# A change to a kernel

A Trainium2 kernel in raw Bass. Each change is traced through the code before it is run; then its result is given, and at the end why.

## The inputs

From the reference program:

~~~python
D_MODEL = 1024
BATCH = 1
SEQ = 512
DEPTH = 1
CHUNK = 64
CONV_CH = D_MODEL
CONV_WIDTH = 31
SG_WIDTH = D_MODEL
SG_HEADS = 8
SG_HEAD_DIM = SG_WIDTH // SG_HEADS
SG_BLOCK = 128
N_GROUPS = 4
EXPERTS_PER_GROUP = 8
N_EXPERTS = N_GROUPS * EXPERTS_PER_GROUP
TOP_K = 2
D_EXPERT = D_MODEL // 2
EXPERT_BLOCK = 256
IN_COLS = 2 * CONV_CH + 2 * SG_WIDTH + 2 * D_MODEL
EPS = 1e-6
N_HEADS_A = 8
HEAD_DIM_A = 64
N_IDX_HEADS = 16
IDX_DIM = 64
TOPK_MAX = 256
N_HEADS_B = 8
QK_NOPE_DIM = 64
QK_ROPE_DIM = 32
V_DIM_B = 64
Q_LORA = 384
KV_LORA = 256
D_MIX = N_HEADS_A * HEAD_DIM_A + N_HEADS_B * V_DIM_B
D_FF = 2816
ROPE_THETA = 10000.0
Q_BLOCK = 128
PROJ_SIZES = (
    N_HEADS_A * HEAD_DIM_A,
    HEAD_DIM_A,
    HEAD_DIM_A,
    N_IDX_HEADS * IDX_DIM,
    IDX_DIM,
    N_IDX_HEADS,
    Q_LORA,
    KV_LORA,
    QK_ROPE_DIM,
)
D_PROJ = sum(PROJ_SIZES)
_drawn_inputs = setup_inputs
def setup_inputs(seed=0):
    out = dict(first_inputs(seed))
    for name, value in second_inputs(seed + 1).items():
        if name != "x":
            out[name + "_2"] = value
    return out
def setup_inputs(seed=0):
    import zlib
    import numpy as np
    out = dict(_drawn_inputs(seed))
    spreads = {}
    factors = {'conv_ln_g': 2.897,
     'sg_ln_g': 3.708,
     'sg_ln_b': 3.307,
     'b_sg': 4.55,
     'b_router_group': 3.818,
     'b_router_expert': 4.312,
     'g_q_lat_2': 5.801,
     'g_kv_lat_2': 3.269,
     'g_ffn2_2': 3.158}
    for name, (base, spread) in spreads.items():
        noise = np.random.default_rng([zlib.crc32(name.encode()), seed]).standard_normal(out[name].shape)
        drawn = base * np.exp(spread * noise) if base else spread * noise
        out[name] = __import__('jax').numpy.asarray(drawn.astype(out[name].dtype))
    for name, factor in factors.items():
        out[name] = (out[name] * factor).astype(out[name].dtype)
    return out
~~~

## The kernel

This version passes the check below. Parts that the changes do not touch are left out, as marked.

~~~python
from contextlib import ExitStack
import numpy as np
import concourse.bass as bass
from concourse import mybir
P = 128
T = 512
TT = T // P
D = 1024
KT = D // P
EPS = 1e-6
CONV_W = 31
PAD = CONV_W - 1
HEADS_SG = 8
DVE_CONV = 6
N_OWN = D // P - DVE_CONV
# ... lines 16 to 29 left out
HA, HDA, HI, HB = 8, 64, 16, 8
# ... lines 31 to 43 left out
C_IN, G_IN, N_IN = 0, 0, 12
C_SGO, G_SGO = 48, 12
# ... lines 46 to 55 left out
K_CB = 640
# ... lines 57 to 60 left out
K_SA, K_CBT, K_SB = K_CA + T, K_CA + 2 * T, K_CA + 3 * T
K_N = K_CA + 4 * T
def constants():
# ... lines 64 to 81 left out
    def angles(dim):
        inv = np.float32(10000.0) ** (-np.arange(0, dim, 2, dtype=np.float32) / np.float32(dim))
        return np.arange(T, dtype=np.float32)[None, :] * inv.astype(np.float32)[:, None]
    a = angles(HDA)[p % (HDA // 2)]
    c[:, K_CA:K_CA + T], c[:, K_SA:K_SA + T] = np.cos(a), np.sin(a)
    b = angles(ROPE)[p % (ROPE // 2)]
    rope = ((p >= NOPE) & (p < NOPE + ROPE))[:, None]
    c[:, K_CBT:K_CBT + T] = np.where(rope, np.cos(b), 1)
    c[:, K_SB:K_SB + T] = np.where(rope, np.sin(b), 0)
    return c
def program(nc, A, out):
    with ExitStack() as ctx:
# ... lines 94 to 98 left out
        xT_ = sb("xT", KT * T)
# ... lines 100 to 102 left out
        stat_mean = sb("stat_mean", T)
        stat_std = sb("stat_std", T)
        eps_t = sb("eps", 1)
        eps_col = eps_t[:, 0:1]
        sq_ = sb("sq", 2 * T)
        vec = sb("vec", 432)
        def tiles(t, n=T):
            return t[:, :].rearrange("p (k n) -> p k n", n=n)
        xT, sq = tiles(xT_), tiles(sq_)
# ... lines 112 to 115 left out
        at = {}
        n_vec = 0
        for name, n in (("b_in", 48), ("conv_b", 8), ("conv_ln_g", 8), ("conv_ln_b", 8), ("b_conv_out", 8),
                        ("sg_ln_g", 8), ("sg_ln_b", 8), ("b_sg_out", 8), ("b_out", 8), ("norm_mix_g", 8),
                        ("norm_ffn_g", 8), ("norm_final_g", 8), ("g_ffn1_2", 8), ("g_mix_2", 8), ("g_ffn2_2", 8),
                        ("g_final_2", 8), ("g_q_lat_2", 3), ("g_kv_lat_2", 2)):
            at[name] = (n_vec, n)
            n_vec += n
        n_conv = n_vec
        n_vec += 8 * CONV_W
        assert n_vec <= 424
        conv_w = vec[:, n_conv:n_conv + 8 * CONV_W].rearrange("p (c j) -> p c j", j=CONV_W)
        def gain_of(name):
            o, n = at[name]
            return vec[:, o:o + n]
        def col(name, k):
            o, n = at[name]
            return vec[:, o + k:o + k + 1]
        both_gains = vec[:, 424:432]
# ... lines 135 to 148 left out
        with ExitStack() as c1:
            hhi_ = c1.enter_context(nc.sbuf_tensor("h_hi", [P, KT * T], F32R))
            hlo_ = c1.enter_context(nc.sbuf_tensor("h_lo", [P, KT * T], F32R))
            with nc.sbuf_tensor("arena1", [P, AR], F32) as ar1:
                pass
            with ExitStack() as c2:
                ahi_ = c2.enter_context(nc.sbuf_tensor("act_hi", [P, FT * T], F32R))
                alo_ = c2.enter_context(nc.sbuf_tensor("act_lo", [P, FT * T], F32R))
                gated_ = c2.enter_context(nc.sbuf_tensor("gated", [P, 4 * T], F32))
            with nc.sbuf_tensor("arena3", [P, AR], F32) as ar3:
                pass
        with nc.sbuf_tensor("expert_input", [P, 2 * KT * T], F32) as hx_:
            pass
        hhi, hlo = tiles(hhi_), tiles(hlo_)
# ... lines 163 to 165 left out
        conv = sig
        APW = PAD + T
        a_pad = ar1[:, 4096:4096 + KT * APW].rearrange("p (k n) -> p k n", n=APW)
        vtok = ar1[:, 4096:8192].rearrange("p (t d) -> p t d", d=D)
        v = tiles(ar1[:, 8448:12544])
        hF = v
        u = tiles(ar1[:, 12544:16640])
        wsg_in = ar1[:, 12544:12544 + 1024].rearrange("p (h k) -> p h k", k=P)
        ga = tiles(ar1[:, 16640:20736])
        x_tok = ar1[:, 16640:20736].rearrange("p (t d) -> p t d", d=D)
        vec_rows = ar1[:, 0:256].rearrange("p (r f) -> p r f", f=P)
        tap_rows = ar1[:, 256:1280]
        x_tok2 = ar1[:, 8448:12544].rearrange("p (t d) -> p t d", d=D)
        gb = xT
        wsgT = ar1[:, 20736:21760].rearrange("p (h q) -> p h q", q=P)
# ... lines 181 to 186 stand in the diff
        h2 = tiles(hx_[:, 0:4096])
        h_tok = hx_[:, 4096:8192].rearrange("p (t d) -> p t d", d=D)
        xg = [ar1[:, 24576 + b * 512:24576 + b * 512 + 512] for b in range(2)]
        y_tok = ar1[:, 0:8192].rearrange("p (t j d) -> p t j d", t=TT, j=TOP)
        y_sum = ar1[:, 8192:12288].rearrange("p (t d) -> p t d", d=D)
        xgT = [raw_[:, b * 512:b * 512 + 512].rearrange("p (c m) -> p c m", m=P) for b in range(2)]
        h_sg = [raw_[:, 1024 + b * 256:1280 + b * 256] for b in range(2)]
        heT = [raw_[:, 1536 + b * 256:1792 + b * 256].rearrange("p (c m) -> p c m", m=P) for b in range(2)]
        y_row = [raw_[:, 2048 + b * 512:2560 + b * 512] for b in range(2)]
        psum = ctx.enter_context(nc.psum_tensor("psum", [P, 8, T], F32))
# ... lines 197 to 217 left out
        sq_r = sem("square_ready")
        sq_u = sem("square_summed")
        tot_r = sem("squares_total")
        gain_r = sem("gains_ready")
        std_r = sem("root_ready")
        h_r = sem("normed_ready")
        hi_r = sem("act_hi_ready")
        lo_r = sem("act_lo_ready")
        dchain = sem("dve_step")
        conv_s = sem("conv_step")
        conv_p = sem("conv_step_of_gpsimd")
        conv_m = sem("conv_product_of_gpsimd")
        mm_r = sem("mean_summed")
        mean_r = sem("mean_ready")
        cen_r = sem("centred_ready")
        nrm_r = sem("layer_normed")
        vn_r = sem("v_ready")
        v_t = sem("v_transposed")
        vt_r = sem("v_on_tokens")
        sv_r = sem("spatial_sum_ready")
        s_r = sem("gate_product_ready")
        c_r = sem("conv_act_ready")
        m_r = sem("mix_ready")
        def group_read(eng, g):
            if g >= 0:
                eng.wait_ge(evac[g % 2], g // 2 + 1)
        chain = {"d": 0}
        def dlink(eng, ins):
            chain["d"] += 1
# ... lines 247 to 260 stand in the diff
                eng.matmul(psum[:, b, :], ones, sq[:, cnt["sq_pe"] % 2, :], start=(k == 0),
                           stop=(k == n - 1)).then_inc(sq_u, 1)
                cnt["sq_pe"] += 1
        def root(eng, b, width=D):
            eng.wait_ge(sq_u, cnt["sq_act"])
            eng.activation(stat_std[:, :], psum[:, b, :], ACT.Sqrt, bias=eps_col, scale=1.0 / width).then_inc(std_r, 1)
        def inverse(eng):
            cnt["inverse"] += 1
            eng.wait_ge(std_r, cnt["inverse"])
            dlink(eng, eng.reciprocal(stat_std[:, :], stat_std[:, :]))
        def scale_rows(eng, dst, src, gain, sem_, n=KT):
            for k in range(n):
                eng.scalar_tensor_tensor(out=dst[:, k, :], in0=src[:, k, :], scalar=col(gain, k), in1=stat_std[:, :],
                                         op0=ALU.mult, op1=ALU.mult).then_inc(sem_, 1)
        def high_parts(eng, src, sem_, base, n=KT):
            for k in range(n):
                eng.wait_ge(sem_, base + k + 1)
                eng.activation(hhi[:, k, :], src[:, k, :], ACT.Copy).then_inc(hi_r, 1)
        def low_parts(eng, src, n=KT):
            for k in range(n):
                cnt["hi_dve"] += 1
                eng.wait_ge(hi_r, cnt["hi_dve"])
                eng.tensor_tensor(hlo[:, k, :], src[:, k, :], hhi[:, k, :].bitcast(F32), ALU.subtract).then_inc(lo_r, 1)
        def gained_high(eng, gain, tile_wait):
            for k in range(KT):
                tile_wait(k)
                eng.activation(hhi[:, k, :], xT[:, k, :], ACT.Identity, scale=gain[:, k:k + 1]).then_inc(hi_r, 1)
        def gained_low(eng, gain, ks):
            for k in ks:
                cnt["hi_dve"] += 1
                eng.wait_ge(hi_r, cnt["hi_dve"])
                eng.scalar_tensor_tensor(out=hlo[:, k, :], in0=xT[:, k, :], scalar=gain[:, k:k + 1],
                                         in1=hhi[:, k, :].bitcast(F32), op0=ALU.mult, op1=ALU.subtract).then_inc(lo_r, 1)
        def add_squares(eng, base, acc):
            eng.wait_ge(sq_r, base + 2)
            eng.tensor_tensor(acc, sq[:, 0, :], sq[:, 1, :], ALU.add).then_inc(sq_u, 2)
            for k in range(2, KT):
                eng.wait_ge(sq_r, base + k + 1)
                eng.wait_ge(sq_u, base + k)
                eng.tensor_tensor(acc, acc, sq[:, (base + k) % 2, :], ALU.add).then_inc(sq_u, 1)
        def total_squares(eng, acc, b):
            cnt["sq_pe"] += KT
            eng.wait_ge(sq_u, cnt["sq_pe"])
            eng.matmul(psum[:, b, :], ones, acc, start=True, stop=True).then_inc(tot_r, 1)
        def root_of_total(eng, dst, b):
            cnt["root"] += 1
            eng.wait_ge(tot_r, cnt["root"])
            eng.activation(dst, psum[:, b, :], ACT.Sqrt, bias=eps_col, scale=1.0 / D).then_inc(std_r, 1)
        def load_chunk(eng, c, slot, src, second=None, n2=0):
            if not isinstance(c, int) or c >= RAW:
                eng.wait_ge(w_lo, c - RAW + 1)
            if second is None:
                eng.dma_start(raw[:, slot, :, :], src).then_inc(w_raw[slot], 16)
            else:
                eng.dma_start(raw[:, slot, :, 0:CN // 2], src).then_inc(w_raw[slot], 16)
                eng.dma_start(raw[:, slot, :, CN // 2:CN], second).then_inc(w_raw2[slot], 16)
        def split_hi(eng, c0, k, i=0, step=0, up=None):
            slot = (c0 + k) % RAW
            eng.wait_ge(w_raw[slot], 16 * ((c0 + k) // RAW + 1) + i * (16 * step // RAW))
            if up is not None:
# ... lines 321 to 324 left out
        def split_lo(eng, c0, k, i=0, step=0):
            slot, s = (c0 + k) % RAW, (c0 + k) % SPLIT
            eng.wait_ge(w_hi, c0 + k + 1 + i * step)
            eng.tensor_tensor(wlo[:, s, :, :], raw[:, slot, :, :], whi[:, s, :, :].bitcast(F32),
                              ALU.subtract).then_inc(w_lo, 1)
# ... lines 330 to 333 left out
        def mul_first(eng, c0, g, base):
            group_read(eng, g - 2)
            for k in range(4):
                eng.wait_ge(lo_r, base + 2 * k + 2)
                mul_chunk(eng, c0, k, g, (2 * k, 2 * k + 1), hhi, hlo, k == 0, k == 3)
        def mul_chunk(eng, c0, k, g, kts, xh, xl, first, last, i=0, step=0):
# ... lines 340 to 347 left out
        def mul_group(eng, c0, g, xh, xl, i=0, step=0):
            if step or g >= 2:
                eng.wait_ge(evac[g % 2], g // 2 + i * (step // 8))
            for k in range(4):
                mul_chunk(eng, c0, k, g, (2 * k, 2 * k + 1), xh, xl, k == 0, k == 3, i, step)
        def mul_groups(eng, c0, g0, n, xh, xl):
            pairs = n // 2
            for j in range(2 if g0 < 2 else 0):
                mul_group(eng, c0 + 4 * j, g0 + j, xh, xl)
            lo = 1 if g0 < 2 else 0
            if pairs - lo > 1:
                with eng.Fori(lo, pairs) as i:
                    for j in range(2):
                        mul_group(eng, c0 + 4 * j, g0 + j, xh, xl, i, 8)
            else:
                for q in range(lo, pairs):
                    for j in range(2):
                        mul_group(eng, c0 + 8 * q + 4 * j, g0 + 2 * q + j, xh, xl)
            if n % 2:
                mul_group(eng, c0 + 4 * (n - 1), g0 + n - 1, xh, xl)
        w_in_v = A["w_in"].rearrange("o (k p) n -> p (o k) n", p=P)
        order = [1024, 1536, 0, 512, 3072, 3584, 2048, 2560, 4096, 4608, 5120, 5632]
        def sp_block1(sp):
# ... lines 371 to 376 left out
            for g in range(N_IN):
                for k in range(4):
                    load_chunk(sp, C_IN + 4 * g + k, k, w_in_v[:, 2 * k:2 * k + 2, order[g]:order[g] + CN])
            for c0, name in ((C_SGO, "w_sg_out"), (C_CVO, "w_conv_out"), (C_WO, "w_out")):
# ... lines 381 to 384 left out
                if c0 == C_SGO:
                    sp.wait_ge(vt_r, TT)
                    sp.dma_start(x_tok2, A["x"].rearrange("o (t p) d -> p (o t) d", p=P)).then_inc(x_in, 16)
        def act_vectors(act):
            for name, (o, n) in at.items():
                src = A[name]
                src = src.rearrange("(k p) -> k p", p=P) if len(src.shape) == 1 else \
                    src.rearrange("o (k p) -> (o k) p", p=P)
                act.dma_start(vec_rows[o % P:o % P + n, o // P, :], src).then_inc(vec_in, 16)
            act.dma_start(tap_rows[0:CONV_W, :], A["conv_w"][0]).then_inc(vec_in, 16)
        def pool_block1(pool):
            pool.memset(eps_t[:, :], EPS).then_inc(eps_r, 1)
            pool.memset(a_pad[:, :, 0:PAD], 0.0).then_inc(pad_r, 1)
            pool.memset(wsgT[:, :, :], 0.0).then_inc(pad_r, 1)
            group_read(pool, 3)
            pool.wait_ge(vec_r, 1)
            for n in range(CONV_W * N_OWN):
                j, c = n // N_OWN, DVE_CONV + n % N_OWN
                if j == 0:
                    pool.tensor_scalar(conv[:, c, :], a_pad[:, c, 0:T], conv_w[:, c, 0:1], col("conv_b", c), ALU.mult,
                                       ALU.add).then_inc(conv_p, 1)
                else:
                    pool.wait_ge(conv_m, n - N_OWN + 1)
# ... lines 408 to 413 stand in the diff
                if j == 1 and q == 0:
                    group_read(act, 3)
                if j >= 2:
                    act.wait_ge(conv_p, N_OWN * (j - 1) + q + 1)
                act.activation(conv_tmp[:, q, :], a_pad[:, c, j:j + T], ACT.Identity,
                               scale=conv_w[:, c, j:j + 1]).then_inc(conv_m, 1)
        def transpose_x(pe, src):
            for k in range(KT):
                for t in range(TT):
                    mm = pe.transpose(psum[:, k, t * P:(t + 1) * P], src[:, t, k * P:(k + 1) * P], ident)
                mm.then_inc(x_t, 1)
        def pe_block1(pe):
# ... lines 426 to 428 left out
            pe.wait_ge(vec_in, 16 * (len(at) + 1))
# ... lines 430 to 433 left out
            for c in range(KT):
                o = n_conv + c * CONV_W
                mm = pe.transpose(psum[:, 5, o:o + CONV_W], tap_rows[0:CONV_W, c * P:(c + 1) * P],
                                  ident[0:CONV_W, 0:CONV_W])
            mm.then_inc(vec_t, 1)
            pe.wait_ge(sg_in, 32)
            for h in range(HEADS_SG):
                mm = pe.transpose(psum[:, 6 + h // 4, (h % 4) * P:(h % 4 + 1) * P], wsg_in[:, h, :], ident)
            mm.then_inc(wsg_t, 1)
# ... lines 443 to 460 stand in the diff
                for k in range(KT):
                    mm = pe.transpose(psum[:, 2 * t + k // 4, (k % 4) * P:(k % 4 + 1) * P],
                                      v[:, k, t * P:(t + 1) * P], ident)
                mm.then_inc(v_t, 1)
            pe.wait_ge(vt_r, TT)
            for h in range(HEADS_SG):
                for t in range(TT):
                    mm = pe.matmul(psum[:, h, t * P:(t + 1) * P], vtok[:, t, h * P:(h + 1) * P], wsgT[:, h, :],
# ... lines 469 to 478 stand in the diff
            group_read(pe, G_CVO + 1)
            pe.wait_ge(x_in, 32)
            transpose_x(pe, x_tok2)
            pe.wait_ge(x_r, 2 * KT)
            pe.wait_ge(lo_r, 4 * KT)
            mul_groups(pe, C_WO, G_WO, 2, hhi, hlo)
        kinds = [ACT.Sigmoid] * 2 + [None] * 2 + [ACT.Gelu] * 4 + [ACT.Sigmoid] * 4
        goal = [sig] * 2 + [a_pad] * 2 + [v] * 2 + [u] * 2 + [ga] * 2 + [gb] * 2
        def act_block1(act):
            def read_group(g):
                if kinds[g] is None:
                    return
                act.wait_ge(w_used, C_IN + 4 * g + 4)
                for m in range(4):
# ... lines 493 to 498 stand in the diff
            root(act, 0)
            act.wait_ge(vec_r, 1)
            high_parts(act, hF, h_r, 0)
            tap = 1
            for g in range(N_IN):
                for k in range(4):
                    if k == 2 and g:
# ... lines 506 to 534 stand in the diff
                act.wait_ge(nrm_r, KT + k + 1)
                act.activation(conv[:, k, :], conv[:, k, :], ACT.Silu, bias=col("conv_ln_b", k),
                               scale=col("conv_ln_g", k)).then_inc(c_r, 1)
            for k in range(4, 8):
                split_hi(act, C_SGO, k)
            for k in range(SPLIT):
                split_hi(act, C_CVO, k)
            act.wait_ge(w_used, C_CVO)
            high_parts(act, conv, c_r, 0)
            for k in range(2, 8):
# ... lines 545 to 550 left out
        def dve_block1(dve):
# ... lines 552 to 555 left out
            dve.tensor_copy(vec[:, 0:n_vec], psum[:, 5, 0:n_vec]).then_inc(vec_r, 1)
# ... lines 557 to 561 left out
            inverse(dve)
# ... lines 563 to 565 left out
            def read_glu(g):
                dve.wait_ge(w_used, C_IN + 4 * g + 4)
                if g == 2:
                    group_read(dve, 0)
                    group_read(dve, 1)
                for m in range(4):
                    k = 4 * (g % 2) + m
                    ins = dve.scalar_tensor_tensor(out=a_pad[:, k, PAD:APW], in0=bank(g, m),
                                                   scalar=col("b_in", order[g] // P + m), in1=sig[:, k, :],
                                                   op0=ALU.add, op1=ALU.mult)
                ins.then_inc(evac[g % 2], 1)
            for g in range(4):
                for k in range(4):
                    if k == 2 and g == 3:
                        read_glu(2)
                    split_lo(dve, C_IN + 4 * g, k)
            split_lo(dve, C_IN + 16, 0)
            split_lo(dve, C_IN + 16, 1)
# ... lines 584 to 617 stand in the diff
            group_read(dve, 6)
            group_read(dve, 7)
            dve.wait_ge(sg_in, 32)
            for h in range(HEADS_SG):
                dve.wait_ge(sv_r, h + 1)
                dlink(dve, dve.tensor_tensor(
                    sg_tmp[:, h % 2, :].rearrange("p (t q) -> p t q", q=P),
                    psum[:, h, :].rearrange("p (t q) -> p t q", q=P),
                    bsg[:, h, :].unsqueeze(1).to_broadcast([P, TT, P]), ALU.add))
                dve.tensor_tensor(u[:, h, :], u[:, h, :], sg_tmp[:, h % 2, :], ALU.mult).then_inc(s_r, 1)
            low_parts(dve, u)
            inverse(dve)
            dve.wait_ge(cen_r, 2 * KT)
            for k in range(2, 4):
                split_lo(dve, C_SGO, k)
            for k in range(KT):
                dve.tensor_tensor(conv[:, k, :], conv[:, k, :], stat_std[:, :], ALU.mult).then_inc(nrm_r, 1)
            def read_gated(g, name, gate):
                dve.wait_ge(w_used, 4 * g + 4)
                group_read(dve, 8 if gate is ga else 10)
                group_read(dve, 9 if gate is ga else 11)
                for m in range(4):
                    k = 4 * (g % 2) + m
                    ins = dve.scalar_tensor_tensor(out=gate[:, k, :], in0=bank(g, m), scalar=col(name, k),
                                                   in1=gate[:, k, :], op0=ALU.add, op1=ALU.mult)
                ins.then_inc(evac[g % 2], 1)
            for k in range(4, 8):
                split_lo(dve, C_SGO, k)
            read_gated(G_SGO, "b_sg_out", gb)
            for k in range(SPLIT):
                split_lo(dve, C_CVO, k)
            read_gated(G_SGO + 1, "b_sg_out", gb)
            low_parts(dve, conv)
            for k in range(2, 6):
                split_lo(dve, C_CVO, k)
            read_gated(G_CVO, "b_conv_out", ga)
            for k in range(6, 8):
                split_lo(dve, C_CVO, k)
            for k in range(SPLIT):
                split_lo(dve, C_WO, k)
            read_gated(G_CVO + 1, "b_conv_out", ga)
            group_read(dve, G_CVO)
            group_read(dve, G_CVO + 1)
            for k in range(KT):
                dve.tensor_tensor(ga[:, k, :], ga[:, k, :], gb[:, k, :], ALU.add).then_inc(m_r, 1)
# ... lines 663 to 668 left out
            for g in (G_WO, G_WO + 1):
                for k in range(2, 6) if g == G_WO else range(6, 8):
                    split_lo(dve, C_WO, k)
                dve.wait_ge(w_used, 4 * g + 4)
                for m in range(4):
                    k = 4 * (g % 2) + m
                    ins = dve.scalar_tensor_tensor(out=xT[:, k, :], in0=bank(g, m), scalar=col("b_out", k),
                                                   in1=xT[:, k, :], op0=ALU.add, op1=ALU.add)
# ... lines 677 to 685 left out
        idx_r = sem("moe_index_ready")
        wr_in = sem("router_in")
        h_dram = nc.dram_tensor("normed_rows", (2 * T, HALF), F32, kind="Internal").ap()
        y_dram = nc.dram_tensor("expert_rows", (2 * TOP * T, HALF), F32, kind="Internal").ap()
# ... lines 690 to 702 left out
        g_max, g_sel, g_w, v1, v2, i1, i2, den = (scratch(TT, 1) for _ in range(8))
# ... lines 704 to 707 left out
        hot = [scratch(TT, EXPERTS) for _ in range(TOP)]
        hots, place = scratch(TT, EXPERTS), scratch(TT, EXPERTS)
        w_tok = [scratch(TT, 1) for _ in range(TOP)]
# ... lines 711 to 716 left out
        pass_hot = stat_mean[:, 0:NA * NPS].rearrange("p (a n) -> p a n", n=NPS)
        over = scratch(EXPERTS, T // CAP)
# ... lines 719 to 723 left out
        def load_expert(sp, e, b):
            def rows(name, k):
                src = A[name].rearrange("o e (k p) n -> (o e) p k n", p=P)
                return src[e] if isinstance(e, int) else src[bass.ds(e, 1)].rearrange("o p k n -> p (o k) n")
# ... lines 728 to 738 left out
        def sp_moe(sp):
# ... lines 740 to 742 left out
            sp.wait_ge(lo_r, 4 * KT)
# ... lines 744 to 750 left out
            with sp.Fori(1, EXPERTS // 2) as i:
                for b in range(2):
                    end = sp.value_load(sched[0:1, bass.ds(S_END + 2 * i - 2 + b, 1)], min_val=0, max_val=PASSES)
# ... lines 754 to 760 left out
        def pe_moe(pe):
            sum_squares(pe, 0)
# ... lines 763 to 855 left out
        def act_moe(act):
# ... lines 857 to 881 left out
            with act.Fori(1, PASSES // 2) as i:
                with act.If(i * 2 < total):
                    two(i)
        def dve_moe(dve):
            dve.wait_ge(tables_in, 16)
            dve.tensor_tensor(both_gains, gain_of("norm_final_g"), gain_of("g_ffn1_2"), ALU.mult).then_inc(gain_r, 1)
            inverse(dve)
            group_read(dve, G_WO)
            group_read(dve, G_WO + 1)
# ... lines 891 to 899 left out
            def first_max(vals, n, best, where, one_hot, tmp):
                link(dve.tensor_reduce(best, vals, AX.X, ALU.max))
                link(dve.tensor_tensor(tmp, vals, bc(best, n), ALU.is_equal))
                link(dve.tensor_scalar(tmp, tmp, -99.0, 99.0, ALU.mult, ALU.add))
                link(dve.tensor_tensor(tmp, tmp, row(n), ALU.add))
# ... lines 905 to 907 left out
            link(dve.tensor_tensor(lg, lg_ps, br.unsqueeze(1).to_broadcast([P, TT, NR]), ALU.add))
# ... lines 909 to 913 left out
            link(dve.tensor_reduce(es, e_all.rearrange("p t g j -> p t j g"), AX.X, ALU.add))
            first_max(es, PER_GROUP, v1, i1, e_hot, e_tmp)
            link(dve.scalar_tensor_tensor(out=es, in0=e_hot, scalar=FAR, in1=es, op0=ALU.mult, op1=ALU.add))
            first_max(es, PER_GROUP, v2, i2, e_hot, e_tmp)
            dve.tensor_tensor(ex[:, :, GROUPS:GROUPS + 1], v2, v1, ALU.subtract).then_inc(moe["exp_in"], 1)
            for j, i_ in enumerate((i1, i2)):
                link(dve.scalar_tensor_tensor(out=i_, in0=g_sel, scalar=float(PER_GROUP), in1=i_, op0=ALU.mult,
                                              op1=ALU.add))
                link(dve.tensor_tensor(hot[j], row(EXPERTS), bc(i_, EXPERTS), ALU.is_equal))
            dve.tensor_tensor(hots, hot[0], hot[1], ALU.add).then_inc(moe["onehot"], 1)
            dve.wait_ge(moe["exp"], 1)
            link(dve.tensor_reduce(g_w, ex[:, :, 0:GROUPS], AX.X, ALU.add))
            link(dve.tensor_scalar(den, ex[:, :, GROUPS:GROUPS + 1], 1.0, None, ALU.add))
# ... lines 927 to 930 left out
            link(dve.tensor_scalar(over, iota(T // CAP).unsqueeze(1).to_broadcast([P, EXPERTS, T // CAP]), float(CAP), None,
                                   ALU.mult))
            link(dve.tensor_tensor(over, psum[:, 1, P:P + EXPERTS].unsqueeze(2).to_broadcast([P, EXPERTS, T // CAP]),
                                   over, ALU.is_gt))
            link(dve.tensor_reduce(n_pass, over, AX.X, ALU.add))
            link(dve.tensor_tensor_scan(p_end, ones[:, 0:EXPERTS], n_pass, 0.0, ALU.mult, ALU.add))
            link(dve.tensor_tensor(p_base, p_end, n_pass, ALU.subtract))
            link(dve.tensor_scalar(p_base, p_base, float(CAP), None, ALU.mult))
            link(dve.tensor_tensor(place, psum[:, 1, 0:TT * EXPERTS].rearrange("p (t e) -> p t e", e=EXPERTS),
                                   p_base.unsqueeze(1).to_broadcast([P, TT, EXPERTS]), ALU.add))
            for j in range(TOP):
                link(dve.tensor_tensor(hot[j], hot[j], place, ALU.mult))
                link(dve.tensor_reduce(pos_f[:, :, j:j + 1], hot[j], AX.X, ALU.add))
                link(dve.tensor_scalar(choice[:, :, j:j + 1], const[:, K_TOK:K_TOK + TT].unsqueeze(2), float(TOP),
                                       j - BIG, ALU.mult, ALU.add))
# ... lines 946 to 966 left out
            link(dve.tensor_reduce(e_of, late, AX.X, ALU.add))
# ... lines 968 to 974 left out
            link(dve.tensor_scalar(e_int[:, 0:NPS], slots[:, 0, :], BIG, None, ALU.add))
            link(dve.tensor_scalar(scatter_row[:, :], e_int[:, 0:NPS], 2.0, half, ALU.mult, ALU.add))
            link(dve.tensor_scalar(e_int[:, 0:NPS], e_int[:, 0:NPS], 1, None, ALU.arith_shift_right))
            link(dve.tensor_scalar(gather_row[:, :], e_int[:, 0:NPS], 2.0, half, ALU.mult, ALU.add))
            dve.tensor_copy(row_weight[:, :], slots[:, 1, :]).then_inc(moe["tables"], 1)
            dve.wait_ge(moe["tables"], 1)
            def pass_(n, b):
# ... lines 982 to 988 left out
                w = row_weight[:, n:n + 1] if isinstance(n, int) else row_weight[:, bass.ds(n, 1)]
# ... lines 990 to 993 left out
            with dve.Fori(1, PASSES // 2) as i:
                with dve.If(i * 2 < total):
                    for b in range(2):
                        pass_(2 * i + b, b)
            for t in range(TT):
                dve.wait_ge(y_in[t], 16)
                dve.tensor_tensor(y_sum[:, t, :], y_tok[:, t, 0, :], y_tok[:, t, 1, :], ALU.add).then_inc(moe["sums"], 1)
            for k in range(KT):
                dve.wait_ge(moe["sum_t"], k + 1)
                dve.tensor_tensor(xT[:, k, :], xT[:, k, :], psum[:, k, :], ALU.add).then_inc(x_r, 1)
        def pool_moe(pool):
            pool.wait_ge(s_r, HEADS_SG)
            pool.wait_ge(lo_r, 2 * KT)
            pool.memset(ar1[:, 24576:25600], 0.0).then_inc(idx_r, 1)
            pool.wait_ge(moe["tables"], 1)
            pool.wait_ge(moe["h_dram"], 16 * TT)
            def gather(n, b):
                if not isinstance(n, int) or n >= 2:
                    pool.wait_ge(moe["x_t"], n - 1 + TT)
                g = gather_row[:, n:n + 1] if isinstance(n, int) else gather_row[:, bass.ds(n, 1)]
                pool.tensor_copy(g_cur[b][:, :], g).then_inc(idx_r, 1)
                first = isinstance(n, int) and n < 2
                pool.wait_ge(idx_r, 2 + n if first else 2 * n)
                pool.sem_inc(moe["begun"], 1)
                pool.indirect_dma_start(xg[b], None, h_dram[:, :], bass.IndirectOffsetOnAxis(ap=g_cur[b][:, 0:1], axis=0),
                                        bounds_check=2 * T - 1, oob_is_err=False).then_inc(gathered[b], 16)
            def scatter(n, b):
                s = scatter_row[:, n:n + 1] if isinstance(n, int) else scatter_row[:, bass.ds(n, 1)]
# ... lines 1022 to 1027 left out
                pool.indirect_dma_start(y_dram[:, :], bass.IndirectOffsetOnAxis(ap=s_cur[b][:, 0:1], axis=0), y_row[b], None,
                                        bounds_check=2 * TOP * T - 1, oob_is_err=False).then_inc(scattered[b], 16)
# ... lines 1030 to 1037 left out
            with pool.Fori(1, PASSES // 2) as i:
# ... lines 1039 to 1055 left out
        sums2 = stat_mean[:, :]
        root1 = ar3[:, 25088:25600]
        over_root = stat_std[:, :].unsqueeze(1).to_broadcast([P, 2, T])
        cnt_std = (STD_BEFORE + 1, STD_BEFORE + 5 + 1)
        def sp_ffn(sp, j):
# ... lines 1061 to 1064 left out
            def load_group(g, i=0):
                c = (g + 2 * i) * H
                cols = slice(c, c + H) if isinstance(c, int) else bass.ds(c, H)
# ... lines 1068 to 1070 left out
            with sp.Fori(0, N_UP // 2) as i:
# ... lines 1072 to 1074 left out
            def load_down(kp, i=0):
                r = 2 * kp + 4 * i
                rows = slice(r, r + 2) if isinstance(r, int) else bass.ds(r, 2)
# ... lines 1078 to 1080 left out
            with sp.Fori(0, N_UP // 2) as i:
# ... lines 1082 to 1084 left out
        def pe_ffn(pe, j):
            mul_first(pe, C_UP[j], G_UP[j], (4 + 2 * j) * KT)
            group_read(pe, G_UP[j] - 1)
            total_squares(pe, sums, 7)
            if j == 0:
                total_squares(pe, sums2, 6)
                pe.wait_ge(s2_r, 1)
            pe.wait_ge(std_r, cnt_std[j])
            mul_groups(pe, C_UP[j] + 4, G_UP[j] + 1, N_UP - 1, hhi, hlo)
            group_read(pe, G_DN[j] - 2)
            def down(kp, i=0):
                pe.wait_ge(flo_r, N_UP * j + kp + 1 + 2 * i)
                for half in range(2):
                    if kp == 0 and half == 1:
                        group_read(pe, G_DN[j] - 1)
# ... lines 1100 to 1102 left out
                    for a in range(CK):
# ... lines 1104 to 1106 left out
                        else:
                            x_h = ahi[:, bass.ds(kt, 1), :].rearrange("p o n -> p (o n)")
                            x_l = alo[:, bass.ds(kt, 1), :].rearrange("p o n -> p (o n)")
# ... lines 1110 to 1115 left out
            with pe.Fori(0, (N_UP - 3) // 2) as i:
# ... lines 1117 to 1120 left out
        def act_ffn(act, j, tile_wait):
# ... lines 1122 to 1130 left out
            gain = both_gains if j == 0 else gain_of("g_ffn2_2")
            if j == 0:
                act.wait_ge(gain_r, 1)
            gained_high(act, gain, tile_wait)
            squares(act, xT, lambda k: None)
            if j == 0:
                squares(act, xT, lambda k: None, gain=gain_of("norm_final_g"))
            group(0, ks=(2, 3))
            group(1, ks=(0, 1))
            root_of_total(act, root1 if j == 0 else stat_std[:, :], 7)
            if j == 0:
                cnt["root"] += 1
                act.wait_ge(tot_r, cnt["root"])
                act.activation(sq[:, 0, :], psum[:, 6, :], ACT.Copy).then_inc(s2_r, 1)
                act.wait_ge(var_r, 1)
                act.activation(stat_std[:, :], sq[:, 1, :], ACT.Sqrt, bias=eps_col, scale=1.0 / D).then_inc(std_r, 1)
            group(1, ks=(2, 3))
            group(2)
            with act.Fori(1, (N_UP - 1) // 2) as i:
# ... lines 1150 to 1157 left out
        def dve_ffn(dve, j):
# ... lines 1159 to 1190 left out
            def roots():
# ... lines 1192 to 1195 left out
                dve.wait_ge(std_r, cnt["inverse"])
# ... lines 1197 to 1199 left out
                dve.tensor_tensor(sq[:, 1, :], sq[:, 1, :], root1, ALU.mult).then_inc(var_r, 1)
# ... lines 1201 to 1205 left out
            gain = both_gains if j == 0 else gain_of("g_ffn2_2")
# ... lines 1207 to 1240 left out
        at_ = {n: sem("att_" + n) for n in ("score", "score_read", "max", "exp", "inverse", "p_pool", "p_act", "p_dve", "p_t", "p_t_in", "out")}
# ... lines 1242 to 1257 left out
        NP, NT = len(p_buf), len(pT_buf)
# ... lines 1259 to 1268 left out
        HQ = NOPE + ROPE
# ... lines 1270 to 1276 left out
        def sp_mix(sp):
            wv = A["w_in_2"].rearrange("o (k p) n -> p (o k) n", p=P)
            def cols(k, dst, src, n, s):
                slot = (C_MIX + k) % RAW
                sp.dma_start(raw[:, slot, :, dst:dst + n], wv[:, 2 * (k % 4):2 * (k % 4) + 2, src:src + n]).then_inc(s, 16)
# ... lines 1282 to 1343 left out
        def pe_mix(pe):
# ... lines 1345 to 1347 left out
            pe.wait_ge(std_r, STD_BEFORE + 3)
# ... lines 1349 to 1351 left out
            for r, (src, kind, _) in enumerate(ropes):
                if r >= 4:
                    pe.wait_ge(mx["rot_read"], r - 3)
                pe.matmul(psum[:, r % 4, :], rot_of[kind], src, start=True, stop=True).then_inc(mx["rot"], 1)
# ... lines 1356 to 1416 left out
        def act_mix(act):
# ... lines 1418 to 1437 left out
            act.activation(wi_tok, kv_ps[:, :, HQ:HQ + HI], ACT.Copy, scale=float(HI * 64) ** -0.5).then_inc(
# ... lines 1439 to 1458 left out
            def exp(u):
                b = units[u][2]
                act.wait_ge(at_["max"], u + 1)
                act.activation(p_buf[u % NP][:, 0:P * (b + 1)], p_buf[u % NP][:, 0:P * (b + 1)], ACT.Exp,
                               bias=neg_max[:, u % NP:u % NP + 1], accum_out=p_sum[:, u % NP:u % NP + 1]).then_inc(
                    at_["exp"], 1)
            def divide(u):
                act.wait_ge(at_["inverse"], u + 1)
                part = p_buf[u % NP][:, 0:P * (units[u][2] + 1)]
                act.activation(part, part, ACT.Identity, scale=p_inv[:, u % NP:u % NP + 1]).then_inc(at_["p_act"], 1)
# ... lines 1469 to 1491 left out
        def dve_mix(dve):
            dsts = [ar3[:, 0:2048], ar3[:, 18688:20736], ar3[:, 20736:22784], ar3[:, 2048:4096], ar3[:, 4096:6144]]
            def read_group(g):
                dve.wait_ge(w_used, C_MIX + 4 * g + 4)
                b = 4 * ((G_MIX + g) % 2)
                dve.tensor_tensor(tiles(dsts[g]), psum[:, b:b + 4, :],
                                  stat_std[:, :].unsqueeze(1).to_broadcast([P, 4, T]), ALU.mult).then_inc(
# ... lines 1499 to 1519 left out
            def rotated(r):
                src, kind, halves = ropes[r]
                dve.wait_ge(mx["rot_read"], r + 1)
                dve.wait_ge(mx["cos"], r + 1)
                if halves is None:
                    dve.tensor_tensor(src, src, pr[:, r % 3, :], ALU.add).then_inc(mx["rope"], 1)
                else:
                    dve.tensor_tensor(kz[0:64, halves[0], :], src[0:64], pr[0:64, r % 3, :], ALU.add)
                    dve.tensor_tensor(kz[64:P, halves[1], :], src[64:P], pr[64:P, r % 3, :], ALU.add).then_inc(
# ... lines 1529 to 1537 left out
            for k in range(3):
                dve.scalar_tensor_tensor(out=mixb[:, CQ + k, :], in0=mixb[:, CQ + k, :], scalar=col("g_q_lat_2", k),
                                         in1=stat_std[:, :], op0=ALU.mult, op1=ALU.mult).then_inc(mx["lat"], 1)
            inverse(dve)
            for k in range(2):
                dve.scalar_tensor_tensor(out=mixb[:, CKV + k, :], in0=mixb[:, CKV + k, :], scalar=col("g_kv_lat_2", k),
                                         in1=stat_std[:, :], op0=ALU.mult, op1=ALU.mult).then_inc(mx["lat"], 1)
            dve.wait_ge(mx["kv_tok"], 2)
            for v_, (h, b) in enumerate(idx_units):
# ... lines 1547 to 1550 left out
                else:
                    dve.wait_ge(mx["acc"], v_ - 2)
                    dve.scalar_tensor_tensor(out=sc[b], in0=part, scalar=w, in1=sc[b], op0=ALU.mult,
                                             op1=ALU.add).then_inc(mx["acc"], 1)
# ... lines 1555 to 1575 left out
            for h in range(HB):
# ... lines 1577 to 1583 left out
                dve.tensor_tensor(qB[pe_rows, h, :], qB[pe_rows, h, :], pr[pe_rows, h % 3, :], ALU.add).then_inc(
# ... lines 1585 to 1587 left out
            def softmax_in(u):
                kind, h, b = units[u]
                S = P * (b + 1)
                if kind == "B":
                    bias, scale = const[:, K_CB + 384 - P * b:K_CB + 512], float(HQ) ** -0.5
                else:
                    bias, scale = triangle if b == 0 else sc[b], float(HDA) ** -0.5
# ... lines 1595 to 1597 left out
                dve.scalar_tensor_tensor(out=p_buf[u % NP][:, 0:S], in0=psum[:, u % 2, 0:S], scalar=scale, in1=bias,
                                         op0=ALU.mult, op1=ALU.add).then_inc(at_["score_read"], 1)
# ... lines 1600 to 1609 left out
            def invert(u):
                dve.wait_ge(at_["exp"], u + 1)
                dve.reciprocal(p_inv[:, u % NP:u % NP + 1], p_sum[:, u % NP:u % NP + 1]).then_inc(at_["inverse"], 1)
            def divide(u):
                dve.wait_ge(at_["inverse"], u + 1)
# ... lines 1615 to 1637 left out
        def pool_mix(pool):
            pool.wait_ge(tables_in, 16)
            pool.wait_ge(sq_u, SQ_BEFORE + 3 * KT)
# ... lines 1641 to 1646 left out
            for r, (src, kind, _) in enumerate(ropes):
                pool.wait_ge(mx["rot"], r + 1)
                pool.tensor_tensor(src, src, cos_of[kind], ALU.mult).then_inc(mx["cos"], 1)
# ... lines 1650 to 1658 left out
            for u in range(0, len(units), 2):
                b = units[u][2]
                pool.wait_ge(at_["inverse"], u + 1)
# ... lines 1662 to 1698 left out
        def _(sp):
# ... lines 1700 to 1706 left out
        def _(pool):
# ... lines 1708 to 1715 left out
        def _(pe):
# ... lines 1717 to 1722 left out
        def _(act):
# ... lines 1724 to 1729 left out
        def _(dve):
# ... lines 1731 to 1757 left out
~~~

## The check

Each version is built for the chip and then run in the instruction-level simulator with its race detector on. The run must end, and the outputs must be finite and agree with the reference within bounds. A version can fail by a data race, a semaphore race, a deadlock, NaN or inf, wrong values, a read of memory that it has not written, or a refusal by the build. The simulator fills memory that was never written with NaN and refuses most reads of bytes that still belong to an earlier tile.

## Change 1, to the kernel above

~~~diff
--- before.py
+++ after.py
@@ -181,6 +181,7 @@
         bsg = ar1[:, 21760:22784].rearrange("p (h q) -> p h q", q=P)
         stat_mean2 = ar1[:, 23808:24320]
         conv_tmp = tiles(ar1[:, 24320:25344])
+        v_squares, conv_squares = conv_tmp[:, 0, :], conv_tmp[:, 1, :]
         sg_tmp = tiles(ar1[:, 22784:23808])
         wgu = [ar1[:, o:o + 8192].rearrange("p (k w n) -> p k w n", k=KT, w=2) for o in (0, 12288)]
         wd = [ar1[:, o:o + 4096].rearrange("p (k n) -> p k n", k=4) for o in (8192, 20480)]
@@ -247,14 +248,15 @@
             ins.then_inc(dchain, 1)
             eng.wait_ge(dchain, chain["d"])
         cnt = dict.fromkeys(("sq_act", "sq_pe", "root", "inverse", "hi_act", "hi_dve", "h_dve", "x_dve"), 0)
+        def square(eng, src, gain=1.0):
+            if cnt["sq_act"] >= 2:
+                eng.wait_ge(sq_u, cnt["sq_act"] - 1)
+            eng.activation(sq[:, cnt["sq_act"] % 2, :], src, ACT.Square, scale=gain).then_inc(sq_r, 1)
+            cnt["sq_act"] += 1
         def squares(eng, src, tile_wait, n=KT, gain=None):
             for k in range(n):
-                if cnt["sq_act"] >= 2:
-                    eng.wait_ge(sq_u, cnt["sq_act"] - 1)
                 tile_wait(k)
-                eng.activation(sq[:, cnt["sq_act"] % 2, :], src[:, k, :], ACT.Square,
-                               scale=1.0 if gain is None else gain[:, k:k + 1]).then_inc(sq_r, 1)
-                cnt["sq_act"] += 1
+                square(eng, src[:, k, :], 1.0 if gain is None else gain[:, k:k + 1])
         def sum_squares(eng, b, n=KT):
             for k in range(n):
                 eng.wait_ge(sq_r, cnt["sq_pe"] + 1)
@@ -408,6 +410,10 @@
                     pool.wait_ge(conv_p, n - N_OWN + 1)
                     pool.tensor_tensor(conv[:, c, :], conv[:, c, :], conv_tmp[:, n % N_OWN, :],
                                        ALU.add).then_inc(conv_p, 1)
+            pool.wait_ge(conv_p, N_OWN * CONV_W)
+            add_squares(pool, KT, v_squares)
+            pool.wait_ge(sq_u, 2 * KT)
+            add_squares(pool, 2 * KT, conv_squares)
         def conv_products(act, j):
             for q in range(N_OWN):
                 c = DVE_CONV + q
@@ -443,18 +449,25 @@
             sum_squares(pe, 0)
             pe.wait_ge(wsg_r, 2)
             pe.wait_ge(lo_r, KT)
-            mul_groups(pe, C_IN, G_IN, N_IN, hhi, hlo)
-            group_read(pe, 10)
-            group_read(pe, 11)
+            mul_groups(pe, C_IN, G_IN, 8, hhi, hlo)
+            for g in (4, 5, 6):
+                group_read(pe, g)
             for k in range(KT):
                 mm = pe.matmul(psum[:, 0, :], ones, v[:, k, :], start=(k == 0), stop=(k == KT - 1))
             mm.then_inc(mm_r, 1)
+            pe.wait_ge(mean_r, 1)
+            mul_groups(pe, C_IN + 32, G_IN + 8, 2, hhi, hlo)
+            group_read(pe, 8)
+            total_squares(pe, v_squares, 0)
+            pe.wait_ge(std_r, 2)
+            mul_groups(pe, C_IN + 40, G_IN + 10, 2, hhi, hlo)
+            group_read(pe, 10)
+            group_read(pe, 11)
             pe.wait_ge(conv_s, DVE_CONV * CONV_W)
             pe.wait_ge(conv_p, N_OWN * CONV_W)
             for k in range(KT):
                 mm = pe.matmul(psum[:, 1, :], ones, conv[:, k, :], start=(k == 0), stop=(k == KT - 1))
             mm.then_inc(mm_r, 1)
-            sum_squares(pe, 2)
             pe.wait_ge(mean_r, 2)
             pe.wait_ge(vn_r, KT)
             for t in range(TT):
@@ -469,10 +482,11 @@
                                    start=True, stop=True)
                 mm.then_inc(sv_r, 1)
             pe.wait_ge(s_r, HEADS_SG)
-            sum_squares(pe, 7)
+            total_squares(pe, conv_squares, 7)
+            pe.wait_ge(lo_r, 2 * KT)
+            mul_group(pe, C_SGO, G_SGO, hhi, hlo)
             pe.wait_ge(std_r, 3)
-            pe.wait_ge(lo_r, 2 * KT)
-            mul_groups(pe, C_SGO, G_SGO, 2, hhi, hlo)
+            mul_group(pe, C_SGO + 4, G_SGO + 1, hhi, hlo)
             pe.wait_ge(lo_r, 3 * KT)
             mul_groups(pe, C_CVO, G_CVO, 2, hhi, hlo)
             group_read(pe, G_CVO)
@@ -493,6 +507,9 @@
                     ins = act.activation(goal[g][:, 4 * (g % 2) + m, :], bank(g, m), kinds[g],
                                          bias=col("b_in", order[g] // P + m))
                 ins.then_inc(evac[g % 2], 1)
+            def scale_mean(j, dst):
+                act.wait_ge(mm_r, j + 1)
+                act.activation(dst[:, :], psum[:, j, :], ACT.Identity, scale=1.0 / D).then_inc(mean_r, 1)
             act_vectors(act)
             act.wait_ge(eps_r, 1)
             squares(act, xT, lambda k: act.wait_ge(x_r, k + 1))
@@ -506,29 +523,35 @@
                         read_group(g - 1)
                     split_hi(act, C_IN + 4 * g, k)
                     if 4 * g + k >= 18:
-                        for _ in range(1 + k % 2):
+                        for _ in range(2):
                             if tap < CONV_W:
                                 conv_products(act, tap)
                                 tap += 1
+                    c = 4 * g + k
+                    if c == 33:
+                        scale_mean(0, stat_mean)
+                    if 34 <= c < 38:
+                        for m in (2 * (c - 34), 2 * (c - 34) + 1):
+                            act.wait_ge(cen_r, m + 1)
+                            square(act, v[:, m, :])
+                    if c == 41:
+                        root_of_total(act, stat_std[:, :], 0)
+                    if 44 <= c < 48:
+                        for m in (2 * (c - 44), 2 * (c - 44) + 1):
+                            act.wait_ge(nrm_r, m + 1)
+                            act.activation(v[:, m, :], v[:, m, :], ACT.Identity, bias=col("sg_ln_b", m),
+                                           scale=col("sg_ln_g", m)).then_inc(vn_r, 1)
             for k in range(SPLIT):
                 split_hi(act, C_SGO, k)
             read_group(N_IN - 1)
-            for j, dst in enumerate((stat_mean, stat_mean2)):
-                act.wait_ge(mm_r, j + 1)
-                act.activation(dst[:, :], psum[:, j, :], ACT.Identity, scale=1.0 / D).then_inc(mean_r, 1)
-            squares(act, v, lambda k: act.wait_ge(cen_r, k + 1))
-            root(act, 2)
-            for k in range(KT):
-                act.wait_ge(nrm_r, k + 1)
-                act.activation(v[:, k, :], v[:, k, :], ACT.Identity, bias=col("sg_ln_b", k),
-                               scale=col("sg_ln_g", k)).then_inc(vn_r, 1)
+            scale_mean(1, stat_mean2)
             for t in range(TT):
                 act.wait_ge(v_t, t + 1)
                 act.activation(vtok[:, t, :], psum[:, 2 * t:2 * t + 2, :].rearrange("p b n -> p (b n)"),
                                ACT.Copy).then_inc(vt_r, 1)
+            squares(act, conv, lambda k: act.wait_ge(cen_r, KT + k + 1))
             high_parts(act, u, s_r, 0)
-            squares(act, conv, lambda k: act.wait_ge(cen_r, KT + k + 1))
-            root(act, 7)
+            root_of_total(act, stat_std[:, :], 7)
             for k in range(2, 4):
                 split_hi(act, C_SGO, k)
             for k in range(KT):
@@ -584,34 +607,35 @@
             read_glu(3)
             group_read(dve, 3)
             dve.wait_ge(pad_r, 1)
-            per, n_split = 3 * CONV_W, 16
-            with dve.Fori(0, DVE_CONV // 3) as i:
-                for n in range(per):
-                    j, q = n // 3, n % 3
+            n_split = 16
+            def convolve(i):
+                for n in range(3 * CONV_W):
+                    j, c = n // 3, 3 * i + n % 3
                     if n >= 3:
-                        dve.wait_ge(conv_s, per * i + n - 2)
-                    c = 3 * i + q
-                    src = a_pad[:, bass.ds(c, 1), j:j + T].rearrange("p o n -> p (o n)")
-                    dst = conv[:, bass.ds(c, 1), :].rearrange("p o n -> p (o n)")
-                    tap = conv_w[:, bass.ds(c, 1), j]
+                        dve.wait_ge(conv_s, 3 * CONV_W * i + n - 2)
+                    src, tap = a_pad[:, c, j:j + T], conv_w[:, c, j:j + 1]
                     if j == 0:
-                        bias = vec[:, bass.ds(at["conv_b"][0] + c, 1)]
-                        dve.tensor_scalar(dst, src, tap, bias, ALU.mult, ALU.add).then_inc(conv_s, 1)
+                        dve.tensor_scalar(conv[:, c, :], src, tap, col("conv_b", c), ALU.mult, ALU.add).then_inc(conv_s, 1)
                     else:
-                        dve.scalar_tensor_tensor(out=dst, in0=src, scalar=tap, in1=dst, op0=ALU.mult,
+                        dve.scalar_tensor_tensor(out=conv[:, c, :], in0=src, scalar=tap, in1=conv[:, c, :], op0=ALU.mult,
                                                  op1=ALU.add).then_inc(conv_s, 1)
-                    k = (n + 1) * n_split // per
-                    if k > n * n_split // per:
-                        split_lo(dve, C_IN + 16, 1 + k, i, n_split)
+                    k = (n + 1) * n_split // (3 * CONV_W)
+                    if k > n * n_split // (3 * CONV_W):
+                        split_lo(dve, C_IN + 16, 1 + k + i * n_split)
+                        if i == 1 and k == 8:
+                            scale_v()
+            def scale_v():
+                inverse(dve)
+                dve.wait_ge(cen_r, KT)
+                for k in range(KT):
+                    dve.tensor_tensor(v[:, k, :], v[:, k, :], stat_std[:, :], ALU.mult).then_inc(nrm_r, 1)
+            convolve(0)
             dve.wait_ge(mean_r, 1)
             group_read(dve, 4)
             group_read(dve, 5)
             for k in range(KT):
                 dve.tensor_tensor(v[:, k, :], v[:, k, :], stat_mean[:, :], ALU.subtract).then_inc(cen_r, 1)
-            inverse(dve)
-            dve.wait_ge(cen_r, KT)
-            for k in range(KT):
-                dve.tensor_tensor(v[:, k, :], v[:, k, :], stat_std[:, :], ALU.mult).then_inc(nrm_r, 1)
+            convolve(1)
             dve.wait_ge(mean_r, 2)
             for k in range(KT):
                 dve.tensor_tensor(conv[:, k, :], conv[:, k, :], stat_mean2[:, :], ALU.subtract).then_inc(cen_r, 1)
~~~

### Trace

1. Hunks in order.
 - Views: `v_squares, conv_squares = conv_tmp[:, 0, :], conv_tmp[:, 1, :]`, which are ar1[24320:24832] and ar1[24832:25344].
 - `square` is split out of `squares`; it touches `sq`, `sq_r`, `sq_u`.
 - Pool: two `add_squares` calls after the convolution, on `sq_u`.
 - PE: the twelve input groups become 8 + 2 + 2, with the v mean (bank 0) and `total_squares` (bank 0) between them. `sum_squares(pe, 2)` is gone, and `total_squares(pe, conv_squares, 7)` replaces the other sum.
 - ACT: `scale_mean`, the v squares, the root and the v affine move into the chunk loop at c = 33, 34..37, 41 and 44..47. The conv squares move before `high_parts(u)`.
 - DVE: the Fori becomes `convolve(0)` and `convolve(1)`, with v centring between them and `scale_v` inside the second.

2. `square` keeps its count: call n waits `sq_u >= n-1` from n = 2. It moves `tile_wait` after nothing but Python order, and both waits precede the activation either way. Scale 1.0 is unchanged. This closes.

3. Do `sq_u` and `sq_r` agree with the Pool sums? `sum_squares(pe, 0)` leaves 8. `add_squares(pool, 8, v_squares)` waits `sq_r >= 10`, increments 2 to reach 10, then for k=2 waits `sq_r >= 11`, `sq_u >= 10`, and for k=7 waits 16 and 15, ending at 16. ACT's square 10 waits 9, met by the jump to 10; square 15 waits 14. The second call runs from 16 to 24. PE's `total_squares` waits 16 and then 24. Pool's first increment is behind `sq_r >= 10`, which ACT reaches only after waiting `sq_u >= 8`, so PE's and Pool's increments do not mix. This closes.

4. Are the slots of `conv_tmp` free when the sums start? Pool waits `conv_p >= N_OWN*CONV_W` = 62, so its own last product reads are complete. ACT's writes of those products are behind `conv_m`, which Pool waited on. Taps 1..30 run at c = 18..32, two per chunk, so no product is written at c = 33 or later. This closes for the start of their life; the end of it is examined in step 9.

5. Can ACT at c = 33 wait for ever? `scale_mean(0)` needs `mm_r` 1, so PE must finish groups 0..7 (chunks 0..31) and see evac for 4, 5, 6. ACT read group 6 at c = 30. `convolve(0)` splits 16+1+k, chunks 18..33, without waiting for the mean. Chunk 33's high part is issued before `scale_mean`. The mean goes into bank 0 after group 6 was read; group 7 holds banks 4..7. PE waits `mean_r` 1 before group 8 reuses banks 0..3. No cycle.

6. Middle trips. `split_lo` in `convolve(1)` covers chunk 33+k: 34..49. ACT's squares at c = 34..37 need `cen_r` 1..8, which DVE gives right after `convolve(0)`; the split for 34 follows. At c = 41 the root needs `tot_r` 1: PE has groups 8 and 9 (chunks 32..39, k up to 6), evac of group 8 (ACT at c = 38) and `sq_u` 16. DVE reaches `scale_v` after splitting 41 (k = 8), whose high part precedes the root. At c = 44 ACT waits `nrm_r`, given by `scale_v`, before DVE's split of 42. Chunk 40 and 41 low parts exist, so PE's group 10 moves after `std_r` 2. The body of `split_hi` that bounds slot reuse is left out; read as waiting for the chunk that held the slot, it finds no cycle here.

7. Banks. Bank 0 takes the v total after `group_read(pe, 8)`, and `std_r` 2 covers its read before group 10. Bank 1 takes the conv mean after groups 10 and 11 are read, and `mean_r` 2 precedes the transposes. Bank 7 takes the conv total after `s_r >= 8`, so DVE has read it. Group 12 uses banks 0..3, and group 13, which needs bank 7, waits `std_r` 3. All accesses are ordered by semaphores, as the Trainium skill's PSUM page asks per bank.

8. `stat_std`: root 2 writes it, `scale_v` inverts and reads it, and root 3 follows ACT's waits on `nrm_r` 8. `v`: mean read before `mean_r` 1, centring after it, squares after `cen_r`, scaling after `std_r` 2 (behind all sums), affine after `nrm_r`, transposes after `vn_r` 8. The x DMA into the same bytes waits `vt_r` 4. `vtok` over `a_pad`: PE's transposes wait `conv_s` 186 and `conv_p` 62, so the convolution reads are finished. `inverse` counts run 1, 2, 3 as `std_r` does. These close.

9. Who next touches the bytes of `conv_squares`? `pool_moe` has `pool.memset(ar1[:, 24576:25600], 0.0)`, which covers all of 24832:25344. Its guards are `pool.wait_ge(s_r, HEADS_SG)` and `pool.wait_ge(lo_r, 2 * KT)`. Formerly the only reader of `conv_tmp` was Pool itself. Now PE reads it in `total_squares(pe, conv_squares, 7)`, with `tot_r` the increment on completion. Is the matmul ahead of the memset?
 `s_r` 8 comes from DVE before PE's matmul is even allowed to issue, since PE itself waits for `s_r` 8. `lo_r` 16 comes from `low_parts(dve, u)`, which waits `hi_r`. Those come from ACT's `high_parts(act, u, s_r, 0)`, placed before `root_of_total(act, stat_std[:, :], 7)`. So neither ACT nor DVE has waited for `tot_r` 2 when `lo_r` reaches 16. Pool waits for no `tot_r` either.

10. Could another chain order it? ACT's conv squares wait only for Pool's `sq_u`. Pool's own `sq_u` 24 orders its write before PE's read, not the read before the memset. DVE's `inverse`, which does depend on the total, follows `low_parts(u)`. The later Pool waits (`moe["tables"]`, `h_dram`) stand after the memset. The Pool queue body around line 1708 is left out, but the printed guards of the memset are the only visible ones. PE's read and Pool's write have no edge between them.

11. How far apart in time? After `s_r` 8 PE runs a 512-column matmul, while ACT makes the last high part, DVE its eight low parts, then Pool starts zeroing. The distance is about two vector operations, so it is not a guarded order. `v_squares` (24576:24832 is shared) is safe: `tot_r` 1, root 2, `nrm_r`, `vn_r` lead on to `s_r`.

12. Weighing: counts, banks and the interleaved waits close without a cycle. The fault found is the unordered pair on ar1[24832:25344]: PE's read of `conv_squares` against Pool's zeroing memset. It exists on every schedule as a missing edge, whatever the values turn out to be. The forecast is a data race reported there.

Verdict before the run: it fails with a data race (chance of passing: 10 in 100).

### Result

The version failed with a data race.

~~~text
RaceCondition: Single-core race (core 0)
WRITE(arena1) without proper synchronization with prior op READ(arena1) which is PE instruction #1292, but this WRITE is only synchronized with PE instructions through #1291.
Prior Instruction I-2276 :  PE Matmult wait:S[square_summed]>=24 out=[dt.float32@psum_set+3584:[[4096, 128], [1, 512]]] in=[dt.float32@arena1_set+24832:[[25600, 128], [1, 512]], dt.float32@const_set+128:[[3272, 128], [1, 128]]] start_tensor_calc=True stop_tensor_calc=True tile_size=(128, 128) tile_position=(0, 0)  update:S[squares_total]++1
Current Instruction I-913 :  PL Memset wait:S[act_lo_ready]>=16 out=[dt.float32@arena1_set+24576:[[25600, 128], [1, 1024]]] mode=Const constant=0  update:S[moe_index_ready]++1
~~~

## Trying a fix

Step 9 found this fault: I-2276 is the PE total that reads `conv_squares` at arena1 24832 and raises `squares_total`; I-913 is the Pool memset at 24576, 1024 wide, held by `act_lo_ready` 16. The memset must also wait for `tot_r` 2.

~~~diff
--- before.py
+++ after.py
@@ -1029,4 +1029,5 @@
             pool.wait_ge(s_r, HEADS_SG)
             pool.wait_ge(lo_r, 2 * KT)
+            pool.wait_ge(tot_r, 2)
             pool.memset(ar1[:, 24576:25600], 0.0).then_inc(idx_r, 1)
             pool.wait_ge(moe["tables"], 1)
~~~

`tot_r` rises to 1 at the v total and to 2 when the conv total completes, so the memset now follows the read. Later totals come after these on PE, so they do not race with the wait. PE issues the conv total after Pool's own sums and needs nothing from `pool_moe`, so no cycle appears. The printed root counts agree. The remaining risk is a later fault hidden by this one, perhaps in lines left out. Chance of passing: 88 in 100.

The patched version passed the check.

The passing run confirms that the added wait removes the reported race and that no other fault shows in the check; it was not run on a chip. The patch cures the fault: `tot_r` 2 is raised when the conv total completes. It gives up only the memset's freedom to start before that matmul completes. The code shows another place: delaying `lo_r` by moving `high_parts(act, u, s_r, 0)` after the root would also order it.

## Why change 1 failed

The deciding rule comes from the message: a write needs a wait that follows the earlier read's completion on the other engine. The Trainium skill's big-picture page likewise calls unsynchronised access by parallel engines a real hazard. Before the change, ACT wrote `conv_tmp` and Pool alone read it: `conv_m` ordered ACT's writes ahead of Pool, and the memset's wait for `s_r` 8 followed Pool's reads, since PE waits for `conv_p` 62 before the work that leads on to `s_r`.

On a chip the memset could zero squares while PE reads them and spoil the conv deviation. Not run.

The trace in hindsight. Steps 9 and 10 decided it: the missing edge that they name is the one reported. One clause of step 10 is false: "ACT's conv squares wait only for Pool's `sq_u`" leaves out their wait on `cen_r`. That wait does not follow the total either, so the finding stands.

Step 11 is false in "The distance is about two vector operations": it starts from `s_r` 8 alone, but the matmul also waits `sq_u` 24, raised by Pool's last add. If `lo_r` 16 is already met then, no printed Pool operation stands between that add and the memset, so the code fixes no distance.

The sums in steps 3 to 6 recount correctly: 8, 16 and 24 for `sq_u`, chunks 18 to 33 and 34 to 49. Step 6's slot reuse rested on the omitted body of `split_hi`, and step 10 allowed for the omitted Pool queue body. The message settles the latter, and the passing run of the patched version shows no deadlock from the former.

To carry over. When scratch gains a reader on another engine, find the next writer of overlapping bytes, whether the change touches it or not and even in a later phase, and check that one of its waits, or an earlier wait in its engine's queue, follows that reader's completion, directly or through other engines.
